# One scheme for all transposed projections: wide hi/lo matmuls in longer runs, with the two PSUM halves summed at evacuation

A Trainium2 kernel in Tile, reviewed for correctness before it was run.

## The reference

~~~python
import jax
import jax.numpy as jnp
from jax import lax
import numpy as np
D_MODEL = 1024
BATCH = 1
SEQ = 256
DEPTH = 2
N_EVEN = (DEPTH + 1) // 2
N_ODD = DEPTH // 2
D_FF = 2816
RMS_EPS = 1e-6
MIX_WIDTH = D_MODEL
GMLP_WIDTH = MIX_WIDTH // 2
GMLP_GROUPS = 4
GMLP_GROUP_DIM = GMLP_WIDTH // GMLP_GROUPS
GMLP_CHUNK = 128
MOBA_WIDTH = MIX_WIDTH - GMLP_WIDTH
MOBA_HEAD_DIM = 128
MOBA_HEADS = MOBA_WIDTH // MOBA_HEAD_DIM
MOBA_BLOCK = 256
MOBA_TOPK = 3
MOBA_Q_CHUNK = 64
ROPE_THETA = 500000.0
ROT_DIM = MOBA_HEAD_DIM // 4
HYB_IN_WIDTH = 2 * GMLP_WIDTH + 3 * MOBA_WIDTH
CONV_WIDTH = 3
CONV_DIM = D_MODEL
NEG_INF = -1e30
kernel_name = 'hybrid_gmlp_moba_shortconv_macaron'
def rms_norm(x, g):
    xf = x.astype(jnp.float32)
    y = xf * lax.rsqrt(jnp.mean(xf * xf, axis=-1, keepdims=True) + RMS_EPS)
    return (y * g.astype(jnp.float32)).astype(x.dtype)
def swiglu(x, w_gate, w_up, w_down):
    return (jax.nn.silu(x @ w_gate) * (x @ w_up)) @ w_down
def partial_rotary(x, positions):
    half = ROT_DIM // 2
    inv_freq = ROPE_THETA ** (-jnp.arange(half, dtype=jnp.float32) / half)
    ang = positions.astype(jnp.float32)[..., None] * inv_freq
    cos = jnp.cos(ang)[:, :, None, :]
    sin = jnp.sin(ang)[:, :, None, :]
    xf = x.astype(jnp.float32)
    x1, x2, rest = xf[..., :half], xf[..., half:ROT_DIM], xf[..., ROT_DIM:]
    out = jnp.concatenate([x1 * cos - x2 * sin, x2 * cos + x1 * sin, rest], axis=-1)
    return out.astype(x.dtype)
def chunked_gmlp(u, v, v_norm, w_s, b_s):
    bsz, seq, _ = u.shape
    v = rms_norm(v, v_norm)
    v = v.reshape(bsz, seq // GMLP_CHUNK, GMLP_CHUNK, GMLP_GROUPS, GMLP_GROUP_DIM)
    causal = jnp.tril(jnp.ones((GMLP_CHUNK, GMLP_CHUNK), dtype=bool))
    w = jnp.where(causal, w_s, 0)
    mixed = jnp.einsum('gts,bnsgc->bntgc', w, v) + b_s.T[:, :, None]
    return u * mixed.reshape(bsz, seq, GMLP_WIDTH)
def moba_attention(q, k, v):
    bsz, seq, nh, hd = q.shape
    seq_p = -(-seq // MOBA_BLOCK) * MOBA_BLOCK
    pad = ((0, 0), (0, seq_p - seq), (0, 0), (0, 0))
    q, k, v = [jnp.pad(t, pad).transpose(0, 2, 1, 3) for t in (q, k, v)]
    nb = seq_p // MOBA_BLOCK
    k_blk = k.reshape(bsz, nh, nb, MOBA_BLOCK, hd)
    v_blk = v.reshape(bsz, nh, nb, MOBA_BLOCK, hd)
    k_mean = jnp.mean(k_blk.astype(jnp.float32), axis=3)
    n_sel = min(MOBA_TOPK, nb - 1)
    scale = hd ** -0.5
    nq = seq_p // MOBA_Q_CHUNK
    q_chunks = q.reshape(bsz, nh, nq, MOBA_Q_CHUNK, hd).transpose(2, 0, 1, 3, 4)
    gather_blocks = jax.vmap(jax.vmap(lambda blk, ix: blk[ix]))
    def one_chunk(args):
        qc, ci = args
        q0 = ci * MOBA_Q_CHUNK
        qblk = q0 // MOBA_BLOCK
        qpos = q0 + jnp.arange(MOBA_Q_CHUNK)
        qf = qc.astype(jnp.float32)
        k_own = lax.dynamic_index_in_dim(k_blk, qblk, axis=2, keepdims=False).astype(jnp.float32)
        v_own = lax.dynamic_index_in_dim(v_blk, qblk, axis=2, keepdims=False).astype(jnp.float32)
        kpos = qblk * MOBA_BLOCK + jnp.arange(MOBA_BLOCK)
        s_own = jnp.einsum('bhqd,bhkd->bhqk', qf, k_own) * scale
        s_own = jnp.where(kpos[None, :] <= qpos[:, None], s_own, NEG_INF)
        if n_sel > 0:
            gate = jnp.einsum('bhqd,bhnd->bhqn', qf, k_mean)
            gate = jnp.where(jnp.arange(nb) < qblk, gate, NEG_INF)
            _, sel = lax.top_k(gate, n_sel)
            valid = sel < qblk
            k_sel = gather_blocks(k_blk, sel).astype(jnp.float32)
            v_sel = gather_blocks(v_blk, sel).astype(jnp.float32)
            s_sel = jnp.einsum('bhqd,bhqnkd->bhqnk', qf, k_sel) * scale
            s_sel = jnp.where(valid[..., None], s_sel, NEG_INF)
            s_sel = s_sel.reshape(bsz, nh, MOBA_Q_CHUNK, n_sel * MOBA_BLOCK)
            p = jax.nn.softmax(jnp.concatenate([s_sel, s_own], axis=-1), axis=-1)
            p_sel = p[..., :n_sel * MOBA_BLOCK].reshape(bsz, nh, MOBA_Q_CHUNK, n_sel, MOBA_BLOCK)
            p_own = p[..., n_sel * MOBA_BLOCK:]
            out = (jnp.einsum('bhqnk,bhqnkd->bhqd', p_sel, v_sel)
                   + jnp.einsum('bhqk,bhkd->bhqd', p_own, v_own))
        else:
            p_own = jax.nn.softmax(s_own, axis=-1)
            out = jnp.einsum('bhqk,bhkd->bhqd', p_own, v_own)
        return out.astype(qc.dtype)
    out = lax.map(one_chunk, (q_chunks, jnp.arange(nq)))
    out = out.transpose(1, 0, 3, 2, 4).reshape(bsz, seq_p, nh, hd)[:, :seq]
    return out.reshape(bsz, seq, nh * hd)
def hybrid_ab_mixer(h, positions, w_in, v_norm, w_s, b_s, w_out):
    bsz, seq, _ = h.shape
    proj = h @ w_in
    cuts = [GMLP_WIDTH, 2 * GMLP_WIDTH, 2 * GMLP_WIDTH + MOBA_WIDTH, 2 * GMLP_WIDTH + 2 * MOBA_WIDTH]
    u, v_g, q, k, v = jnp.split(proj, cuts, axis=-1)
    a_out = chunked_gmlp(jax.nn.gelu(u), jax.nn.gelu(v_g), v_norm, w_s, b_s)
    heads = (bsz, seq, MOBA_HEADS, MOBA_HEAD_DIM)
    q = partial_rotary(q.reshape(heads), positions)
    k = partial_rotary(k.reshape(heads), positions)
    b_out = moba_attention(q, k, v.reshape(heads))
    return jnp.concatenate([a_out, b_out], axis=-1) @ w_out
def short_conv_mixer(h, w_in, conv_w, w_out):
    proj = h @ w_in
    b_gate, c_gate, xin = jnp.split(proj, 3, axis=-1)
    z = c_gate * xin
    y = lax.conv_general_dilated(z, conv_w[:, None, :], window_strides=(1,),
                                 padding=[(CONV_WIDTH - 1, 0)],
                                 dimension_numbers=('NWC', 'WIO', 'NWC'),
                                 feature_group_count=CONV_DIM)
    return (b_gate * y) @ w_out
def setup_inputs(seed: int = 0) -> dict:
    key = jax.random.key(seed)
    ks = jax.random.split(key, 16)
    def nrm(k, shape, fan_in):
        return jax.random.normal(k, shape, jnp.float32) * (fan_in ** -0.5)
    def gain(k, shape):
        return 1.0 + 0.02 * jax.random.normal(k, shape, jnp.float32)
    return {
        'x': jax.random.normal(ks[0], (BATCH, SEQ, D_MODEL), jnp.float32),
        'positions': jnp.broadcast_to(jnp.arange(SEQ, dtype=jnp.int32)[None, :], (BATCH, SEQ)),
        'ffn_norm': gain(ks[1], (DEPTH, 2, D_MODEL)),
        'ffn_w_gate': nrm(ks[2], (DEPTH, 2, D_MODEL, D_FF), D_MODEL),
        'ffn_w_up': nrm(ks[3], (DEPTH, 2, D_MODEL, D_FF), D_MODEL),
        'ffn_w_down': nrm(ks[4], (DEPTH, 2, D_FF, D_MODEL), D_FF),
        'mix_norm': gain(ks[5], (DEPTH, D_MODEL)),
        'hyb_w_in': nrm(ks[6], (N_EVEN, D_MODEL, HYB_IN_WIDTH), D_MODEL),
        'gmlp_v_norm': gain(ks[7], (N_EVEN, GMLP_WIDTH)),
        'gmlp_w_s': nrm(ks[8], (N_EVEN, GMLP_GROUPS, GMLP_CHUNK, GMLP_CHUNK), GMLP_CHUNK),
        'gmlp_b_s': 1.0 + 0.1 * jax.random.normal(ks[9], (N_EVEN, GMLP_GROUPS, GMLP_CHUNK), jnp.float32),
        'hyb_w_out': nrm(ks[10], (N_EVEN, MIX_WIDTH, D_MODEL), MIX_WIDTH),
        'conv_w_in': nrm(ks[11], (N_ODD, D_MODEL, 3 * CONV_DIM), D_MODEL),
        'conv_w': nrm(ks[12], (N_ODD, CONV_WIDTH, CONV_DIM), CONV_WIDTH),
        'conv_w_out': nrm(ks[13], (N_ODD, CONV_DIM, D_MODEL), CONV_DIM),
        'final_norm': gain(ks[14], (D_MODEL,)),
    }
def reference(x, positions, ffn_norm, ffn_w_gate, ffn_w_up, ffn_w_down, mix_norm,
              hyb_w_in, gmlp_v_norm, gmlp_w_s, gmlp_b_s, hyb_w_out,
              conv_w_in, conv_w, conv_w_out, final_norm):
    for layer in range(DEPTH):
        x = x + 0.5 * swiglu(rms_norm(x, ffn_norm[layer, 0]), ffn_w_gate[layer, 0],
                             ffn_w_up[layer, 0], ffn_w_down[layer, 0])
        h = rms_norm(x, mix_norm[layer])
        i = layer // 2
        if layer % 2 == 0:
            x = x + hybrid_ab_mixer(h, positions, hyb_w_in[i], gmlp_v_norm[i], gmlp_w_s[i],
                                    gmlp_b_s[i], hyb_w_out[i])
        else:
            x = x + short_conv_mixer(h, conv_w_in[i], conv_w[i], conv_w_out[i])
        x = x + 0.5 * swiglu(rms_norm(x, ffn_norm[layer, 1]), ffn_w_gate[layer, 1],
                             ffn_w_up[layer, 1], ffn_w_down[layer, 1])
    return rms_norm(x, final_norm)
_drawn_inputs = setup_inputs
def setup_inputs(seed=0):
    import zlib
    import numpy as np
    out = dict(_drawn_inputs(seed))
    spreads = {}
    factors = {'ffn_norm': 2.903, 'gmlp_v_norm': 24.603, 'final_norm': 8.257, 'gmlp_b_s': 3.157}
    for name, (base, spread) in spreads.items():
        noise = np.random.default_rng([zlib.crc32(name.encode()), seed]).standard_normal(out[name].shape)
        drawn = base * np.exp(spread * noise) if base else spread * noise
        out[name] = jnp.asarray(drawn.astype(out[name].dtype))
    for name, factor in factors.items():
        out[name] = (out[name] * factor).astype(out[name].dtype)
    return out
~~~

## The kernel before

This version passed the check below.

~~~python
import math
from contextlib import ExitStack
import numpy as np
import concourse.bass as bass
import concourse.tile as tile
from concourse import mybir
from concourse._compat import with_exitstack
F32 = mybir.dt.float32
FR = mybir.dt.float32r
I32 = mybir.dt.int32
AF = mybir.ActivationFunctionType
ALU = mybir.AluOpType
AX = mybir.AxisListType
PSUM = bass.MemoryType.PSUM
P = 128
S = 256
NT = S // P
D = 1024
KB = D // P
FF = 2816
FB = FF // P
EPS = 1e-6
H = 4
HD = 128
HALF = 16
NEG = -1e30
RAW_BUFS = 3
W_BUFS = 4
AHEAD = W_BUFS - 1
class Weights:
    def __init__(self, nc, pool, sources):
        self.nc, self.pool, self.src = nc, pool, sources
        self.loaded = self.highs = self.lows = self.used = 0
        self.raw, self.parts, self.queue = {}, {}, []
    def load_piece(self, i, s, e):
        src = self.src[i]
        _, a, b = src.shape
        if i not in self.raw:
            self.raw[i] = self.pool.tile([P, a, b], F32, tag="raw", bufs=RAW_BUFS, name=f"raw{i}")
            self.loaded = i + 1
        self.nc.sync.dma_start(self.raw[i][:, s:e], src[:, s:e])
    def load(self):
        while self.loaded < min(len(self.src), self.lows + RAW_BUFS):
            i = self.loaded
            self.load_piece(i, 0, self.src[i].shape[1])
    def part(self, i, tag):
        _, a, b = self.src[i].shape
        parts = self.parts.setdefault(i, {})
        if tag not in parts:
            parts[tag] = self.pool.tile([P, a, b], FR, tag=tag, bufs=W_BUFS, name=f"{tag}{i}")
        return parts[tag]
    def high(self, i, s, e):
        self.nc.scalar.activation(self.part(i, "whi")[:, s:e], self.raw[i][:, s:e], AF.Copy)
        self.highs = i + 1
    def low(self, i, s, e):
        hi, lo = self.part(i, "whi"), self.part(i, "wlo")
        self.nc.vector.tensor_tensor(lo[:, s:e], self.raw[i][:, s:e], hi[:, s:e].bitcast(F32), op=ALU.subtract)
        self.lows = i + 1
        if e == self.src[i].shape[1]:
            del self.raw[i]
            self.load()
    def afterwards(self, fn):
        self.queue.append(fn)
    def catch_up(self):
        n = min(len(self.src), self.used + AHEAD)
        while self.highs < n:
            self.high(self.highs, 0, self.src[self.highs].shape[1])
        self.flush(min(len(self.src), self.used + AHEAD - 1))
    def flush(self, n=None):
        while self.lows < (self.highs if n is None else n):
            self.low(self.lows, 0, self.src[self.lows].shape[1])
        queue, self.queue = self.queue, []
        for fn in queue:
            fn()
    def next(self, later=False):
        i = self.used
        self.used += 1
        if not later:
            self.catch_up()
        parts = self.parts.pop(i)
        return parts["whi"], parts["wlo"]
@with_exitstack
def block_kernel(ctx: ExitStack, tc: tile.TileContext, a, out):
    nc = tc.nc
    const = ctx.enter_context(tc.tile_pool(name="const", bufs=1))
    wpool = ctx.enter_context(tc.tile_pool(name="w", bufs=1))
    act = ctx.enter_context(tc.tile_pool(name="act", bufs=1))
    psum = ctx.enter_context(tc.tile_pool(name="psum", bufs=1, space=PSUM))
    ctx.enter_context(tc.manual_schedule())
    def ps():
        return psum.tile([P, 2, 512], F32, tag="ps", bufs=3, name="ps")
    def misc():
        return psum.tile([P, 512], F32, tag="misc", bufs=2, name="misc")
    def cols(w):
        return w.rearrange("(kb p) c -> p kb c", p=P)
    def ffn_sources(l, s, natural):
        g, u, d = (cols(a[n][l, s]) for n in ("ffn_w_gate", "ffn_w_up", "ffn_w_down"))
        for p in range(FB // 2):
            yield g[:, :, p * 256:(p + 1) * 256]
            yield u[:, :, p * 256:(p + 1) * 256]
        if natural:
            for c in range(2):
                for f in range(0, FB, 4):
                    yield d[:, f:min(f + 4, FB), c * 512:(c + 1) * 512]
        else:
            for dp in range(KB // 2):
                for f in range(0, FB, 8):
                    yield d[:, f:min(f + 8, FB), dp * 256:(dp + 1) * 256]
    def all_sources():
        yield from ffn_sources(0, 0, False)
        w = cols(a["hyb_w_in"][0])
        u = 0
        for c in (2, 3, 1, None, 4, None):
            if c is None:
                yield w[:, :, u * 256:(u + 1) * 256]
                u += 1
            else:
                for k in range(0, KB, 4):
                    yield w[:, k:k + 4, c * 512:(c + 1) * 512]
        w = cols(a["hyb_w_out"][0])
        for c in range(4):
            yield w[:, :, c * 256:(c + 1) * 256]
        yield from ffn_sources(0, 1, False)
        yield from ffn_sources(1, 0, False)
        w = cols(a["conv_w_in"][0])
        for c in range(4):
            for part in (1, 2, 0):
                yield w[:, :, part * 1024 + c * 256:part * 1024 + (c + 1) * 256]
        w = cols(a["conv_w_out"][0])
        for c in range(4):
            yield w[:, :, c * 256:(c + 1) * 256]
        yield from ffn_sources(1, 1, True)
    W = Weights(nc, wpool, list(all_sources()))
    ident = const.tile([P, P], F32, name="ident")
    nc.gpsimd.memset(ident, 0.0)
    nc.gpsimd.affine_select(out=ident, in_=ident, compare_op=ALU.not_equal, fill=1.0, base=0,
                            pattern=[[-1, P]], channel_multiplier=1)
    ones = const.tile([P, P], F32, name="ones")
    nc.vector.memset(ones, 1.0)
    causal = const.tile([P, NT * P], F32, name="causal")
    nc.gpsimd.memset(causal, 0.0)
    nc.gpsimd.affine_select(out=causal, in_=causal, compare_op=ALU.is_ge, fill=NEG, base=(NT - 1) * P,
                            pattern=[[-1, NT * P]], channel_multiplier=1)
    warm = const.tile([P, 1], F32, name="warm")
    gains = {}
    def gain_rows(dma, sources):
        rows = act.tile([P, P], F32, tag="rows", bufs=2, name="rows")
        nc.vector.memset(rows, 0.0)
        r0 = 0
        for _, v in sources:
            dma.dma_start(rows[r0:r0 + v.shape[0]], v)
            r0 += v.shape[0]
        def columns():
            m = misc()
            nc.tensor.transpose(m[:, :P], rows, ident)
            g = const.tile([P, r0], F32, name=f"gains_{sources[0][0]}")
            nc.vector.tensor_copy(g, m[:, :r0])
            c = 0
            for name, v in sources:
                gains[name] = g[:, c:c + v.shape[0]]
                c += v.shape[0]
        return columns
    def gain(name, i):
        return gains[name][:, i:i + 1]
    def mm_t(dst, w, x, start, stop):
        whi, wlo = w
        nc.tensor.matmul(dst, whi, x, start=start, stop=False, skip_group_check=True)
        nc.tensor.matmul(dst[:, :S], wlo, x[:, :S], start=False, stop=stop, skip_group_check=True)
    def mm_t2(dst, ws, xs, start, stop):
        for i, ((whi, _), x) in enumerate(zip(ws, xs)):
            nc.tensor.matmul(dst, whi, x, start=start and i == 0, stop=False, skip_group_check=True)
        for i, ((_, wlo), x) in enumerate(zip(ws, xs)):
            nc.tensor.matmul(dst[:, :S], wlo, x[:, :S], start=False, stop=stop and i == 1, skip_group_check=True)
    def mm_s(dst, w, x, start, stop):
        whi, wlo = w
        nc.tensor.matmul(dst[:, :S], whi, x[:, :S], start=start, stop=False, skip_group_check=True)
        nc.tensor.matmul(dst[:, :S], whi, x[:, S:], start=False, stop=False, skip_group_check=True)
        nc.tensor.matmul(dst[:, :S], wlo, x[:, :S], start=False, stop=stop, skip_group_check=True)
    def mm_n(dst, x, w, start, stop):
        (whi, wlo), (xhi, xlo) = w, x
        nc.tensor.matmul(dst, xhi, whi, start=start, stop=False, skip_group_check=True)
        nc.tensor.matmul(dst, xhi, wlo, start=False, stop=False, skip_group_check=True)
        nc.tensor.matmul(dst, xlo, whi, start=False, stop=stop, skip_group_check=True)
    def rsqrt(dst, src, scale, bias=EPS):
        n = src.shape[-1]
        def tmp(name, dtype=F32):
            return act.tile([P, n], dtype, tag=f"rs_{name}{n}", bufs=1, name=f"rs_{name}")
        v, h, q, z = tmp("v"), tmp("h", I32), tmp("q"), tmp("z")
        nc.vector.tensor_scalar(v, src, scale, bias, op0=ALU.mult, op1=ALU.add)
        nc.vector.tensor_scalar(h, v.bitcast(I32), 1, None, op0=ALU.logical_shift_right)
        nc.vector.tensor_scalar(h, h, -1.0, float(0x5F1FFFF9), op0=ALU.mult, op1=ALU.add)
        y = h.bitcast(F32)
        k = 0.375
        nc.vector.scalar_tensor_tensor(q, y, -0.703952253 * k, y, op0=ALU.mult, op1=ALU.mult)
        nc.vector.tensor_tensor(q, q, v, op=ALU.mult)
        nc.vector.scalar_tensor_tensor(z, q, 0.703952253 * 2.38924456 * k, y, op0=ALU.add, op1=ALU.mult)
        nc.vector.scalar_tensor_tensor(q, z, 1.0 / (k * k), z, op0=ALU.mult, op1=ALU.mult)
        nc.vector.tensor_tensor(q, q, v, op=ALU.mult)
        nc.vector.scalar_tensor_tensor(q, q, -10.0 / 3.0, q, op0=ALU.add, op1=ALU.mult)
        nc.vector.scalar_tensor_tensor(dst, q, 5.0, z, op0=ALU.add, op1=ALU.mult)
    def rsqrt_root(dst, src, scale, bias):
        v, q, y = (act.tile([P, 1], F32, tag=f"rr_{name}", bufs=1, name=f"rr_{name}") for name in "vqy")
        nc.scalar.activation(y, src, AF.Sqrt, scale=scale, bias=bias)
        nc.vector.tensor_scalar(v, src, scale, bias, op0=ALU.mult, op1=ALU.add)
        nc.vector.reciprocal(y, y)
        nc.vector.scalar_tensor_tensor(q, y, -0.5, y, op0=ALU.mult, op1=ALU.mult)
        nc.vector.tensor_tensor(q, q, v, op=ALU.mult)
        nc.vector.scalar_tensor_tensor(dst, q, 1.5, y, op0=ALU.add, op1=ALU.mult)
    def half(t, b):
        return t[:, b * S:(b + 1) * S]
    xT = [const.tile([P, 2 * S], F32, name=f"xT{c}") for c in range(KB // 2)]
    class Norm:
        def __init__(self, gain_of):
            self.gain_of = gain_of
            self.x = [None] * KB
            self.acc = act.tile([P, 2 * S], F32, tag="acc", bufs=1, name="acc")
            self.sums = self.rstd = self.rbc = None
        def parts(self, c, src):
            for b in range(2):
                d = 2 * c + b
                self.x[d] = act.tile([P, 2 * S], FR, tag=f"x{d}", name=f"x{d}")
                nc.scalar.activation(half(self.x[d], 0), half(src, b), AF.Copy, scale=self.gain_of(d))
            for b in range(2):
                d = 2 * c + b
                hi, lo = half(self.x[d], 0), half(self.x[d], 1)
                nc.vector.scalar_tensor_tensor(lo, half(src, b), self.gain_of(d), hi.bitcast(F32),
                                               op0=ALU.mult, op1=ALU.subtract)
        def squares(self, c):
            if c == 0:
                nc.scalar.activation(self.acc, xT[c], AF.Square)
            else:
                sq = act.tile([P, 2 * S], F32, tag="sq", bufs=2, name="sq")
                nc.scalar.activation(sq, xT[c], AF.Square)
                nc.vector.tensor_tensor(self.acc, self.acc, sq, op=ALU.add)
            if c == KB // 2 - 1:
                self.sums = act.tile([P, S], F32, tag="sums", bufs=1, name="sums")
                nc.vector.tensor_tensor(self.sums, half(self.acc, 0), half(self.acc, 1), op=ALU.add)
        def column(self):
            m = misc()
            for t in range(NT):
                nc.tensor.matmul(m[:, t:t + 1], self.sums[:, t * P:(t + 1) * P], ones[:, :1], start=True, stop=True)
            self.rstd = act.tile([P, NT], F32, tag="rstd", bufs=1, name="rstd")
            rsqrt(self.rstd, m[:, :NT], 1.0 / D)
        def broadcast(self):
            m = misc()
            nc.tensor.matmul(m[:, :S], ones, self.sums, start=True, stop=True)
            self.rbc = act.tile([P, 1, S], F32, tag="rbc", bufs=1, name="rbc")
            rsqrt(self.rbc[:, 0], m[:, :S], 1.0 / D)
            self.rbc2 = self.rbc.to_broadcast([P, 2, S])
    def residual(norm, y, scale, halves=2):
        for c in y:
            for b in range(halves):
                nc.vector.scalar_tensor_tensor(pair(xT[c]), y[c][:, :, b * S:(b + 1) * S], scale, pair(xT[c]),
                                               op0=ALU.mult, op1=ALU.add)
        for c in y:
            norm.parts(c, xT[c])
    def pair(t):
        return t.rearrange("p (b s) -> p b s", b=2)
    def big(name, dtype=F32):
        return act.tile([P, 2, 512], dtype, tag="h", bufs=11, name=name)
    def split(src, j, late=False):
        x = big(f"hx{j}", FR)
        hi, lo = x[:, :, :S], x[:, :, S:]
        nc.scalar.activation(hi, pair(src), AF.Copy)
        def low():
            nc.vector.tensor_tensor(lo, pair(src), hi.bitcast(F32), op=ALU.subtract)
        if late:
            W.afterwards(low)
        else:
            low()
        return [x[:, b] for b in range(2)]
    def copied(p, tag):
        r = act.tile([P, 2 * S], F32, tag=tag, bufs=2, name=tag)
        nc.scalar.activation(pair(r), p, AF.Copy)
        return r
    def added(p, tag):
        r = copied(p[:, :, S:], tag)
        nc.vector.tensor_tensor(pair(r), pair(r), p[:, :, :S], op=ALU.add)
        return r
    def by_token(x, row, tag):
        r = x if len(x.shape) == 2 else act.tile([P, 2 * S], F32, tag=tag, bufs=2, name=tag)
        nc.vector.tensor_tensor(pair(r), pair(x) if len(x.shape) == 2 else x, row.to_broadcast([P, 2, S]),
                                op=ALU.mult)
        return r
    def wcol(w, k, c):
        return w[0][:, k, c * P:(c + 1) * P], w[1][:, k, c * P:(c + 1) * P]
    def t_step(tiles, k, x, start, stop, mm=mm_t):
        for w, p in tiles:
            for b in range(2):
                mm(p[:, b], wcol(w, k, b), x, start, stop)
    def open_pairs(xs, order=range(KB), mm=mm_t):
        tiles = [(W.next(later=i > 0), ps()) for i in range(2)]
        W.flush()
        order = list(order)
        for k in order:
            t_step(tiles, k, xs[k], k == order[0], k == order[-1], mm)
        return [p for _, p in tiles]
    def t_pair(xs, mid=None, mm=mm_t):
        w, p = W.next(), ps()
        for b in range(2):
            if b and mid is not None:
                mid()
            if mm is mm_t:
                for k in range(0, len(xs), 2):
                    mm_t2(p[:, b], [wcol(w, k + i, b) for i in range(2)], xs[k:k + 2], k == 0, k + 2 == len(xs))
                continue
            for k in range(len(xs)):
                mm(p[:, b], wcol(w, k, b), xs[k], k == 0, k == len(xs) - 1)
        return p
    def out_projection(h, norm, order):
        ys = open_pairs(h, order, mm_s)
        W.catch_up()
        residual(norm, dict(enumerate(ys)), 1.0, 1)
        done = range(2)
        for c in range(2, KB // 2):
            y = t_pair(h, mm=mm_s)
            for d in done:
                norm.squares(d)
            residual(norm, {c: y}, 1.0, 1)
            done = [c]
        norm.squares(c)
    def ffn(norm, nxt, hooks=None, opened=None):
        h = []
        def gated(g, u):
            s, v = (by_token(x, norm.rbc, tag) for x, tag in ((g, "ev_g"), (u, "ev_u")))
            nc.scalar.activation(s, s, AF.Silu)
            nc.vector.tensor_tensor(v, s, v, op=ALU.mult)
            h.extend(split(v, len(h), True))
        def block_pair(p, tag):
            if not opened or p > 3:
                return added(t_pair(norm.x), tag)
            y = t_pair(norm.x, mm=mm_s)[:, :, :S]
            return copied(y, tag) if p == 1 else y
        if opened:
            g0, u0 = (copied(p[:, :, :S], tag) for p, tag in zip(opened, ("ev_g", "ev_u")))
        else:
            g0, u0 = (added(p, tag) for p, tag in zip(open_pairs(norm.x), ("ev_g", "ev_u")))
        W.catch_up()
        for p in range(1, FB // 2):
            g = block_pair(p, "ev_g")
            if p == 1:
                if opened:
                    W.flush()
                norm.broadcast()
                if not opened:
                    gated(g0, u0)
            u = block_pair(p, "ev_u")
            if p == 1 and opened:
                W.flush()
                gated(g0, u0)
            gated(g, u)
            if hooks and p in hooks:
                hooks[p]()
        if nxt is None:
            return h
        for c in range(KB // 2):
            y = ps()
            for f0 in range(0, FB, 8):
                w = W.next()
                for b in range(2):
                    for f in range(f0, min(f0 + 8, FB), 2):
                        mm_t2(y[:, b], [wcol(w, f + i - f0, b) for i in range(2)], h[f:f + 2], f == 0, f == FB - 2)
            residual(nxt, {c: y}, 0.5)
            nxt.squares(c)
        return None
    small = {}
    def load_small():
        small["turn"] = gain_rows(nc.sync, [
            ("mix", a["mix_norm"].rearrange("l (b p) -> (l b) p", p=P)),
            ("vn", a["gmlp_v_norm"].rearrange("l (b p) -> (l b) p", p=P)),
            ("cw", a["conv_w"].rearrange("l i (b p) -> (l i b) p", p=P))])
        pos = small["pos"] = const.tile([P, NT], I32, name="pos_i")
        nc.sync.dma_start(pos, a["positions"][0].rearrange("(t p) -> p t", p=P))
        invf = small["invf"] = const.tile([P, HALF], F32, name="invf")
        nc.sync.dma_start(invf, bass.AP(tensor=a["inv_freq"].tensor, offset=a["inv_freq"].offset,
                                        ap=[[0, P], [1, HALF]]))
        w_s = small["w"] = const.tile([P, H, P], F32, name="w_s")
        nc.sync.dma_start(w_s, a["gmlp_w_s"][0].rearrange("g t s -> t g s"))
        b_bc = small["b"] = const.tile([P, H, P], F32, name="b_bc")
        nc.sync.dma_start(b_bc, bass.AP(tensor=a["gmlp_b_s"].tensor, offset=a["gmlp_b_s"].offset,
                                        ap=[[0, P], [P, H], [1, P]]))
        nc.gpsimd.affine_select(out=w_s, in_=w_s, compare_op=ALU.is_ge, fill=0.0, base=0,
                                pattern=[[0, H], [-1, P]], channel_multiplier=1)
    def v3(x):
        return x.rearrange("p (t i) -> p t i", t=NT)
    def angles():
        n = NT * HALF
        def tmp(name):
            return const.tile([P, n], F32, name=name)
        posf = const.tile([P, NT, 1], F32, name="posf")
        nc.vector.tensor_copy(posf[:, :, 0], small["pos"])
        ang, k, kh, kl = tmp("ang"), tmp("ang_k"), tmp("ang_kh"), tmp("ang_kl")
        nc.vector.tensor_tensor(v3(ang), posf.to_broadcast([P, NT, HALF]),
                                small["invf"][:, None, :].to_broadcast([P, NT, HALF]), op=ALU.mult)
        big_c = 1.5 * 2.0 ** 23
        two_pi = 2.0 * math.pi
        c1 = math.floor(two_pi * 2 ** 9) / 2 ** 9
        c2 = math.floor((two_pi - c1) * 2 ** 21) / 2 ** 21
        c3 = two_pi - c1 - c2
        nc.vector.tensor_scalar(k, ang, 1.0 / two_pi, big_c, op0=ALU.mult, op1=ALU.add)
        nc.vector.tensor_scalar(k, k, -big_c, None, op0=ALU.add)
        nc.vector.tensor_scalar(kh, k, 2.0 ** -11, big_c, op0=ALU.mult, op1=ALU.add)
        nc.vector.tensor_scalar(kh, kh, -big_c, 2.0 ** 11, op0=ALU.add, op1=ALU.mult)
        nc.vector.tensor_tensor(kl, k, kh, op=ALU.subtract)
        for m, c in ((kh, c1), (kl, c1), (kh, c2), (kl, c2), (k, c3)):
            nc.vector.scalar_tensor_tensor(ang, m, -c, ang, op0=ALU.mult, op1=ALU.add)
        lim = 3.1415925
        nc.vector.tensor_scalar(ang, ang, lim, -lim, op0=ALU.min, op1=ALU.max)
        ng = tmp("ang_c")
        nc.vector.scalar_tensor_tensor(ng, ang, -1.0, ang, op0=ALU.mult, op1=ALU.max)
        nc.vector.tensor_scalar(ng, ng, -1.0, math.pi / 2, op0=ALU.mult, op1=ALU.add)
        small["ang"] = ang, ng
    def sines():
        ang, ng = small["ang"]
        sn, cs = (const.tile([P, NT * HALF], F32, name=name) for name in ("sin1", "cos1"))
        nc.scalar.activation(sn, ang, AF.Sin)
        nc.scalar.activation(cs, ng, AF.Sin)
        small["sc"] = sn, cs
    def tables():
        sn, cs = small["sc"]
        cc = const.tile([P, NT, 1, 2, HALF], F32, name="cos2")
        ss = const.tile([P, NT, 1, 2, HALF], F32, name="sin2")
        for j in range(2):
            nc.vector.tensor_copy(cc[:, :, 0, j], v3(cs))
        nc.vector.tensor_scalar(ss[:, :, 0, 0], v3(sn), -1.0, None, op0=ALU.mult)
        nc.vector.tensor_copy(ss[:, :, 0, 1], v3(sn))
        small["rot"] = cc, ss
    def turn_small():
        small["turn"]()
        wp = misc()
        for g in range(H):
            nc.tensor.transpose(wp[:, g * P:(g + 1) * P], small["w"][:, g], ident)
        w_t = small["wt"] = const.tile([P, H, P], F32, name="w_t")
        nc.scalar.activation(w_t.rearrange("p g t -> p (g t)"), wp, AF.Copy)
    turn = gain_rows(nc.scalar, [("ffn", a["ffn_norm"].rearrange("l s (b p) -> (l s b) p", p=P))])
    nc.scalar.activation(warm, ones[:, :1], AF.Silu)
    xin = act.tile([P, NT, D], F32, tag="xn", bufs=1, name="xin")
    x_src = a["x"][0].rearrange("(t p) d -> p t d", p=P)
    def load_x(c):
        nc.sync.dma_start(xin[:, :, c * S:(c + 1) * S], x_src[:, :, c * S:(c + 1) * S])
    load_x(0)
    for c in range(KB // 2):
        W.load_piece(0, 2 * c, 2 * c + 2)
        for j in ((1,), (2, 3), (), ())[c]:
            load_x(j)
        W.load_piece(1, 2 * c, 2 * c + 2)
    W.load_piece(2, 0, KB)
    m = misc()
    for _ in range(6):
        nc.tensor.matmul(m[:, :P], ones, ones, start=True, stop=True)
    turn()
    norm = Norm(lambda d: gain("ffn", d))
    turned = []
    def turn_x(c, p):
        for b in range(2):
            for t in range(NT):
                nc.tensor.transpose(p[:, b * S + t * P:b * S + (t + 1) * P],
                                    xin[:, t, (2 * c + b) * P:(2 * c + b + 1) * P], ident)
        turned.append(p)
    def prepare(c):
        s, e = 2 * c, 2 * c + 2
        W.high(0, s, e)
        W.low(0, s, e)
        norm.parts(c, turned[c])
        W.high(1, s, e)
        W.low(1, s, e)
    for c in range(2):
        turn_x(c, misc())
        prepare(c)
    opened = [(tuple(W.part(i, tag) for tag in ("whi", "wlo")), ps()) for i in range(2)]
    for k in range(KB):
        t_step(opened, k, norm.x[k], k == 0, k == KB - 1, mm_s)
        if k == 1:
            p = ps()
            for c in range(2, KB // 2):
                turn_x(c, p[:, c - 2])
            for c in range(2, KB // 2):
                prepare(c)
    for _ in opened:
        W.next(later=True)
    for c in (2, 3):
        nc.vector.tensor_copy(xT[c], turned[c])
    W.high(2, 0, KB)
    W.low(2, 0, KB)
    for c in (0, 1):
        nc.scalar.activation(xT[c], turned[c], AF.Copy)
    for c in range(KB // 2):
        norm.squares(c)
    W.high(3, 0, KB)
    W.low(3, 0, KB)
    def start_hybrid():
        sines()
        turn_small()
    nxt = Norm(lambda d: gain("mix", d))
    ffn(norm, nxt, {5: load_small, 7: angles, 8: start_hybrid, 9: tables}, [p for _, p in opened])
    norm = nxt
    def project(mid=None):
        p = ps()
        for c in range(2):
            w = W.next()
            for kk in range(4):
                k = 4 * c + kk
                for t in range(NT):
                    mm_n(p[:, t], tuple(half(norm.x[k], j)[:, t * P:(t + 1) * P] for j in range(2)),
                         (w[0][:, kk], w[1][:, kk]), k == 0, k == KB - 1)
            if c == 0 and mid is not None:
                mid()
        return p
    def scaled(p, name, func=AF.Copy):
        r = big(name)
        for t in range(NT):
            nc.scalar.activation(r[:, t], p[:, t], func, scale=norm.rstd[:, t:t + 1])
        return [r[:, t] for t in range(NT)]
    def rotary(xs):
        cc, ss = small["rot"]
        for t, x in enumerate(xs):
            v = x.rearrange("p (h e) -> p h e", h=H)
            rot = v[:, :, :2 * HALF].rearrange("p h (j i) -> p h j i", j=2)
            ta = act.tile([P, H, 2, HALF], F32, tag="rot_a", bufs=2, name="rot_a")
            tb = act.tile([P, H, 2, HALF], F32, tag="rot_b", bufs=2, name="rot_b")
            nc.vector.tensor_tensor(ta, rot, cc[:, t].to_broadcast([P, H, 2, HALF]), op=ALU.mult)
            for j in range(2):
                nc.vector.tensor_tensor(tb[:, :, j], rot[:, :, 1 - j], ss[:, t, :, j].to_broadcast([P, H, HALF]),
                                        op=ALU.mult)
            nc.vector.tensor_tensor(rot, ta, tb, op=ALU.add)
    def heads_t(xs, name):
        r, p = big(name), ps()
        for t, x in enumerate(xs):
            for h in range(H):
                nc.tensor.transpose(p[:, t, h * P:(h + 1) * P], x[:, h * P:(h + 1) * P], ident)
        for t in range(NT):
            nc.scalar.activation(r[:, t], p[:, t], AF.Copy)
        return [r[:, t] for t in range(NT)]
    q_ps = project()
    norm.column()
    state = {}
    def take_q():
        state["q"] = scaled(q_ps, "q")
        rotary(state["q"])
    k_ps = project(take_q)
    norm.broadcast()
    def take_k():
        state["k"] = scaled(k_ps, "k")
        rotary(state["k"])
        state["qt"] = heads_t(state["q"], "qT")
    vg_ps = project(take_k)
    q_t, k_t = state["qt"], heads_t(state["k"], "kT")
    vg = scaled(vg_ps, "vg", AF.Gelu_apprx_tanh)
    ssq = act.tile([P, NT], F32, tag="ssq", name="ssq")
    for t in range(NT):
        junk = act.tile([P, 512], F32, tag="ev_g", bufs=2, name="junk")
        nc.scalar.activation(junk, vg[t], AF.Square, accum_out=ssq[:, t:t + 1])
    groups = []
    sc = HD ** -0.5
    def scores():
        s0p, s1p = misc(), ps()
        pr0, pr1 = big("prob0"), big("prob1")
        for h in range(H):
            hs = slice(h * P, (h + 1) * P)
            nc.tensor.matmul(s0p[:, hs], q_t[0][:, hs], k_t[0][:, hs], start=True, stop=True)
        for h in range(H):
            hs = slice(h * P, (h + 1) * P)
            for t in range(NT):
                o = (h % 2) * S + t * P
                nc.tensor.matmul(s1p[:, h // 2, o:o + P], q_t[1][:, hs], k_t[t][:, hs], start=True, stop=True)
        for pr, sp, t, n in ((pr0[:, 0], s0p, 0, 4), (pr1[:, 0], s1p[:, 0], 1, 2), (pr1[:, 1], s1p[:, 1], 1, 2)):
            keys = (t + 1) * P
            pr = pr.rearrange("p (h k) -> p h k", h=n)
            nc.vector.tensor_tensor(pr, sp.rearrange("p (h k) -> p h k", h=n),
                                    causal[:, None, (NT - 1 - t) * P:].to_broadcast([P, n, keys]), op=ALU.add)
            mx = act.tile([P, H], F32, tag="mx", bufs=3, name="mx")
            sm = act.tile([P, H], F32, tag="sm", bufs=3, name="sm")
            nc.vector.tensor_reduce(mx[:, :n], pr, axis=AX.X, op=ALU.max)
            nc.vector.tensor_scalar(mx[:, :n], mx[:, :n], -sc, None, op0=ALU.mult)
            for h in range(n):
                nc.scalar.activation(pr[:, h], pr[:, h], AF.Exp, bias=mx[:, h:h + 1], scale=sc,
                                     accum_out=sm[:, h:h + 1])
            groups.append((t, n, pr, sm))
        r2 = act.tile([P, NT], F32, tag="vrstd", name="vrstd")
        rsqrt(r2, ssq, 1.0 / 512)
        for t in range(NT):
            nc.vector.tensor_scalar(vg[t], vg[t], r2[:, t:t + 1], None, op0=ALU.mult)
    def normalize():
        for t, n, pr, sm in groups:
            nc.vector.reciprocal(sm[:, :n], sm[:, :n])
            nc.vector.tensor_tensor(pr, pr, sm[:, :n, None].to_broadcast([P, n, (t + 1) * P]), op=ALU.mult)
    def gate(p):
        u = act.tile([P, 2 * S], F32, tag="ev_u", bufs=2, name="u")
        nc.vector.tensor_tensor(pair(u), p[:, :, :S], norm.rbc2, op=ALU.mult)
        nc.scalar.activation(u, u, AF.Gelu_apprx_tanh)
        return u
    def gated(c, u):
        nc.vector.tensor_tensor(mixed[c], mixed[c], u, op=ALU.mult)
        return split(mixed[c], f"c{c}")
    u_ps = t_pair(norm.x, scores, mm=mm_s)
    u0 = gate(u_ps)
    normalize()
    v_ps = project()
    v_sb = scaled(v_ps, "v")
    pt_ab, pt_c = big("pt_ab"), big("pt_c")
    pt_a = [pt_ab[:, c].rearrange("p (h k) -> p h k", h=2) for c in range(2)]
    pt_b = pt_c[:, 0].rearrange("p (h k) -> p h k", h=H)
    p = misc()
    for h in range(H):
        nc.tensor.transpose(p[:, h * P:(h + 1) * P], groups[0][2][:, h], ident)
    for c in range(2):
        nc.vector.tensor_copy(pt_a[c][:, :, :P], p[:, c * S:(c + 1) * S].rearrange("p (h k) -> p h k", h=2))
    p = ps()
    for c in range(2):
        for kt in range(NT):
            for h in range(2):
                o = (2 * kt + h) * P
                nc.tensor.transpose(p[:, c, o:o + P], groups[1 + c][2][:, h, kt * P:(kt + 1) * P], ident)
    for c in range(2):
        nc.scalar.activation(pt_a[c][:, :, P:], p[:, c, :S].rearrange("p (h k) -> p h k", h=2), AF.Copy)
        nc.scalar.activation(pt_b[:, 2 * c:2 * c + 2], p[:, c, S:].rearrange("p (h k) -> p h k", h=2), AF.Copy)
    mixed = []
    def mix():
        ms, m_ps = big("mixed"), ps()
        for c in range(2):
            p = m_ps[:, c]
            for b in range(2):
                g = 2 * c + b
                for n in range(NT):
                    o = b * S + n * P
                    nc.tensor.matmul(p[:, o:o + P], vg[n][:, g * P:(g + 1) * P], small["wt"][:, g],
                                     start=True, stop=True)
        for c in range(2):
            p, m = m_ps[:, c], ms[:, c]
            for b in range(2):
                g = 2 * c + b
                nc.vector.scalar_tensor_tensor(
                    half(m, b).rearrange("p (n t) -> p n t", n=NT), half(p, b).rearrange("p (n t) -> p n t", n=NT),
                    gain("vn", g), small["b"][:, g:g + 1].to_broadcast([P, NT, P]), op0=ALU.mult, op1=ALU.add)
            mixed.append(m)
    heads = []
    def attend():
        o_ps = [misc(), misc()]
        for c in range(2):
            p = o_ps[c]
            for b in range(2):
                h = 2 * c + b
                hs = slice(h * P, (h + 1) * P)
                nc.tensor.matmul(half(p, b), v_sb[0][:, hs], pt_a[c][:, b], start=True, stop=False)
                nc.tensor.matmul(p[:, b * S + P:(b + 1) * S], v_sb[1][:, hs], pt_b[:, h], start=False, stop=True)
        for c in range(2):
            heads.extend(split(o_ps[c], f"c{c + 2}"))
    u_ps = t_pair(norm.x, mix, mm=mm_s)
    cat = gated(0, u0)
    attend()
    cat += gated(1, gate(u_ps)) + heads
    nxt = Norm(lambda d: gain("ffn", KB + d))
    out_projection(cat, nxt, (0, 1, 4, 5, 6, 7, 2, 3))
    norm = nxt
    nxt = Norm(lambda d: gain("ffn", 2 * KB + d))
    ffn(norm, nxt)
    norm = nxt
    nxt = Norm(lambda d: gain("mix", KB + d))
    ffn(norm, nxt)
    norm = nxt
    conv = []
    def convolve(c, cp, xp, r2):
        z = act.tile([P, 2, S + 2], F32, tag="z", bufs=2, name="z")
        nc.vector.memset(z[:, :, 0:2], 0.0)
        y = by_token(cp, r2, "ev_g")
        nc.vector.tensor_tensor(z[:, :, 2:], xp, pair(y), op=ALU.mult)
        for b in range(2):
            d = 2 * c + b
            nc.scalar.activation(half(y, b), z[:, b, 2:], AF.Copy, scale=gain("cw", 2 * KB + d))
        for i in (1, 0):
            for b in range(2):
                d = 2 * c + b
                nc.vector.scalar_tensor_tensor(half(y, b), z[:, b, i:i + S], gain("cw", i * KB + d), half(y, b),
                                               op0=ALU.mult, op1=ALU.add)
        nc.vector.tensor_tensor(pair(y), pair(y), norm.rbc2, op=ALU.mult)
        return y
    def conv_pair():
        return t_pair(norm.x, mm=mm_s)[:, :, :S]
    first = []
    for p, tag in zip(open_pairs(norm.x, mm=mm_s), ("ev_g", "ev_u")):
        first.append(copied(p[:, :, :S], tag))
    W.catch_up()
    cp, xp = first[0], pair(first[1])
    bp = pair(copied(conv_pair(), "ev_u"))
    W.flush()
    norm.broadcast()
    r2bc = act.tile([P, S], F32, tag=f"rs_v{S}", bufs=1, name="r2bc")[:, None, :]
    nc.vector.tensor_tensor(r2bc, norm.rbc, norm.rbc, op=ALU.mult)
    for c in range(KB // 2):
        if c == 0:
            cn = copied(conv_pair(), "ev_g")
            W.flush()
            y = convolve(c, cp, xp, r2bc)
        nc.vector.tensor_tensor(pair(y), bp, pair(y), op=ALU.mult)
        conv += split(y, f"v{c}")
        if c < KB // 2 - 1:
            cp, xp = cn if c == 0 else conv_pair(), conv_pair()
            y = convolve(c + 1, cp, xp, r2bc)
            bp = conv_pair()
    nxt = Norm(lambda d: gain("ffn", 3 * KB + d))
    out_projection(conv, nxt, range(KB))
    norm = nxt
    xn = act.tile([P, NT, D], F32, tag="xn", bufs=1, name="xn")
    g_bc = const.tile([P, D], F32, name="g_bc")
    def load_final():
        nc.sync.dma_start(g_bc, bass.AP(tensor=a["final_norm"].tensor, offset=a["final_norm"].offset,
                                        ap=[[0, P], [1, D]]))
    def back():
        for c in range(2):
            p2 = ps()
            for t in range(NT):
                p = p2[:, t]
                for j in range(4):
                    src = xT[2 * c + j // 2][:, (j % 2) * S + t * P:(j % 2) * S + (t + 1) * P]
                    nc.tensor.transpose(p[:, j * P:(j + 1) * P], src, ident)
            for t in range(NT):
                p = p2[:, t]
                nc.vector.tensor_copy(xn[:, t, c * 512:(c + 1) * 512], p)
    h = ffn(norm, None, {3: load_final, 5: back})
    def down(y, w, f0, fs, t, lo, hi):
        ts_ = slice(t * P, (t + 1) * P)
        for f in fs:
            mm_n(y, tuple(half(h[f], j)[:, ts_] for j in range(2)), (w[0][:, f - f0, lo:hi], w[1][:, f - f0, lo:hi]),
                 f == 0, f == FB - 1)
    def finish(y, t, lo, hi, part):
        o = xn[:, t, lo:hi]
        nc.vector.scalar_tensor_tensor(o, y, 0.5, o, op0=ALU.mult, op1=ALU.add)
        junk = act.tile([P, 512], F32, tag="ev_g", bufs=2, name="junk")
        nc.scalar.activation(junk[:, :hi - lo], o, AF.Square, accum_out=part)
    def gained(t, lo, hi):
        nc.vector.tensor_tensor(xn[:, t, lo:hi], xn[:, t, lo:hi], g_bc[:, lo:hi], op=ALU.mult)
    sums = [act.tile([P, 4], F32, tag="ssq_f", bufs=2, name=f"ssq_f{t}") for t in range(NT)]
    base = [act.tile([P, 1], F32, tag="base", bufs=2, name=f"base{t}") for t in range(NT)]
    rf = [act.tile([P, 1], F32, tag="rfin", bufs=2, name=f"rfin{t}") for t in range(NT)]
    blocks = [range(f, min(f + 4, FB)) for f in range(0, FB, 4)]
    p0, p1 = ps(), ps()
    y0 = [p0[:, t] for t in range(NT)]
    for fs in blocks:
        w = W.next()
        for t in range(NT):
            down(y0[t], w, fs[0], fs, t, 0, 512)
    y1 = [[(p1[:, 0], 512, 1024)], [(misc(), 512, 768), (misc(), 768, 1024)]]
    for fs in blocks[:2]:
        w = W.next()
        if fs[0] == 0:
            for t in range(NT):
                finish(y0[t], t, 0, 512, sums[t][:, 0:1])
                nc.vector.tensor_scalar(base[t], sums[t][:, 0:1], 1.0 / D, EPS, op0=ALU.mult, op1=ALU.add)
                gained(t, 0, 512)
        for t in range(NT):
            for y, lo, hi in y1[t]:
                down(y[:, :hi - lo], w, fs[0], fs, t, lo - 512, hi - 512)
    last = [(fs, W.next()) for fs in blocks[2:]]
    for t in range(NT):
        for j, (y, lo, hi) in enumerate(y1[t]):
            y = y[:, :hi - lo]
            for fs, w in last:
                down(y, w, fs[0], fs, t, lo - 512, hi - 512)
            finish(y, t, lo, hi, sums[t][:, 1 + j:2 + j])
            if hi < D:
                nc.vector.scalar_tensor_tensor(base[t], sums[t][:, 1 + j:2 + j], 1.0 / D, base[t],
                                               op0=ALU.mult, op1=ALU.add)
                gained(t, lo, hi)
            else:
                rsqrt_root(rf[t], sums[t][:, 1 + j:2 + j], 1.0 / D, base[t])
                o = act.tile([P, 512], F32, tag="sq", bufs=2, name="out_a")
                nc.scalar.activation(o, xn[:, t, :512], AF.Copy, scale=rf[t])
                nc.sync.dma_start(out[0, t * P:(t + 1) * P, :512], o)
                o = act.tile([P, 512], F32, tag="ev_u", bufs=2, name="out_b")
                if lo > 512:
                    nc.vector.tensor_scalar(o[:, :lo - 512], xn[:, t, 512:lo], rf[t], None, op0=ALU.mult)
                nc.vector.scalar_tensor_tensor(o[:, lo - 512:], xn[:, t, lo:], rf[t], g_bc[:, lo:],
                                               op0=ALU.mult, op1=ALU.mult)
                nc.scalar.dma_start(out[0, t * P:(t + 1) * P, 512:], o)
_INS = ["x", "positions", "ffn_norm", "ffn_w_gate", "ffn_w_up", "ffn_w_down", "mix_norm", "hyb_w_in", "gmlp_v_norm",
        "gmlp_w_s", "gmlp_b_s", "hyb_w_out", "conv_w_in", "conv_w", "conv_w_out", "final_norm"]
def kernel(**inputs):
    import concourse.bacc as bacc
    from concourse.bass_utils import run_bass_kernel_spmd
    nc = bacc.Bacc("TRN2", target_bir_lowering=False, num_devices=1)
    arrays, args = {}, {}
    def give(name, v):
        arrays[f"in_{name}"] = v
        args[name] = nc.dram_tensor(f"in_{name}", v.shape, mybir.dt.from_np(v.dtype), kind="ExternalInput").ap()
    for name in _INS:
        give(name, np.ascontiguousarray(inputs[name]))
    give("inv_freq", (500000.0 ** (-np.arange(HALF) / HALF)).astype(np.float32))
    out = nc.dram_tensor("out", (1, S, D), F32, kind="ExternalOutput").ap()
    with tile.TileContext(nc) as tc:
        block_kernel(tc, args, out)
    r = run_bass_kernel_spmd(nc, [arrays], core_ids=[0])
    return r.results[0]["out"]
~~~

## The change

The kernel had two ways to form a split-precision transposed product. One made three narrow matmuls per block; the other made one 512-column matmul over the hi and lo activations plus one narrow low-weight matmul, with the halves added afterwards. The change drops the narrow form and uses the wide form everywhere: the opening of the first FFN, the gMLP gate, the conv projections and both output projections. It also replaces the two-block helper by `mm_run`, which issues every high-weight matmul of its run first and then every low-weight one. The aim is fewer TensorE instructions and one evacuation path, `added`, or a two-half `residual`.

~~~diff
--- before.py
+++ after.py
@@ -165,18 +165,15 @@
     def mm_t(dst, w, x, start, stop):
         whi, wlo = w
         nc.tensor.matmul(dst, whi, x, start=start, stop=False, skip_group_check=True)
         nc.tensor.matmul(dst[:, :S], wlo, x[:, :S], start=False, stop=stop, skip_group_check=True)
-    def mm_t2(dst, ws, xs, start, stop):
+    def mm_run(dst, ws, xs, start, stop):
+        n = len(xs)
         for i, ((whi, _), x) in enumerate(zip(ws, xs)):
             nc.tensor.matmul(dst, whi, x, start=start and i == 0, stop=False, skip_group_check=True)
         for i, ((_, wlo), x) in enumerate(zip(ws, xs)):
-            nc.tensor.matmul(dst[:, :S], wlo, x[:, :S], start=False, stop=stop and i == 1, skip_group_check=True)
-    def mm_s(dst, w, x, start, stop):
-        whi, wlo = w
-        nc.tensor.matmul(dst[:, :S], whi, x[:, :S], start=start, stop=False, skip_group_check=True)
-        nc.tensor.matmul(dst[:, :S], whi, x[:, S:], start=False, stop=False, skip_group_check=True)
-        nc.tensor.matmul(dst[:, :S], wlo, x[:, :S], start=False, stop=stop, skip_group_check=True)
+            nc.tensor.matmul(dst[:, :S], wlo, x[:, :S], start=False, stop=stop and i == n - 1,
+                             skip_group_check=True)
     def mm_n(dst, x, w, start, stop):
         (whi, wlo), (xhi, xlo) = w, x
         nc.tensor.matmul(dst, xhi, whi, start=start, stop=False, skip_group_check=True)
         nc.tensor.matmul(dst, xhi, wlo, start=False, stop=False, skip_group_check=True)
@@ -246,11 +243,11 @@
             nc.tensor.matmul(m[:, :S], ones, self.sums, start=True, stop=True)
             self.rbc = act.tile([P, 1, S], F32, tag="rbc", bufs=1, name="rbc")
             rsqrt(self.rbc[:, 0], m[:, :S], 1.0 / D)
             self.rbc2 = self.rbc.to_broadcast([P, 2, S])
-    def residual(norm, y, scale, halves=2):
+    def residual(norm, y, scale):
         for c in y:
-            for b in range(halves):
+            for b in range(2):
                 nc.vector.scalar_tensor_tensor(pair(xT[c]), y[c][:, :, b * S:(b + 1) * S], scale, pair(xT[c]),
                                                op0=ALU.mult, op1=ALU.add)
         for c in y:
             norm.parts(c, xT[c])
@@ -283,41 +280,36 @@
                                 op=ALU.mult)
         return r
     def wcol(w, k, c):
         return w[0][:, k, c * P:(c + 1) * P], w[1][:, k, c * P:(c + 1) * P]
-    def t_step(tiles, k, x, start, stop, mm=mm_t):
+    def t_step(tiles, k, x, start, stop):
         for w, p in tiles:
             for b in range(2):
-                mm(p[:, b], wcol(w, k, b), x, start, stop)
-    def open_pairs(xs, order=range(KB), mm=mm_t):
+                mm_t(p[:, b], wcol(w, k, b), x, start, stop)
+    def open_pairs(xs, order=range(KB)):
         tiles = [(W.next(later=i > 0), ps()) for i in range(2)]
         W.flush()
         order = list(order)
         for k in order:
-            t_step(tiles, k, xs[k], k == order[0], k == order[-1], mm)
+            t_step(tiles, k, xs[k], k == order[0], k == order[-1])
         return [p for _, p in tiles]
-    def t_pair(xs, mid=None, mm=mm_t):
+    def t_pair(xs, mid=None):
         w, p = W.next(), ps()
         for b in range(2):
             if b and mid is not None:
                 mid()
-            if mm is mm_t:
-                for k in range(0, len(xs), 2):
-                    mm_t2(p[:, b], [wcol(w, k + i, b) for i in range(2)], xs[k:k + 2], k == 0, k + 2 == len(xs))
-                continue
-            for k in range(len(xs)):
-                mm(p[:, b], wcol(w, k, b), xs[k], k == 0, k == len(xs) - 1)
+            mm_run(p[:, b], [wcol(w, k, b) for k in range(len(xs))], xs, True, True)
         return p
     def out_projection(h, norm, order):
-        ys = open_pairs(h, order, mm_s)
+        ys = open_pairs(h, order)
         W.catch_up()
-        residual(norm, dict(enumerate(ys)), 1.0, 1)
+        residual(norm, dict(enumerate(ys)), 1.0)
         done = range(2)
         for c in range(2, KB // 2):
-            y = t_pair(h, mm=mm_s)
+            y = t_pair(h)
             for d in done:
                 norm.squares(d)
-            residual(norm, {c: y}, 1.0, 1)
+            residual(norm, {c: y}, 1.0)
             done = [c]
         norm.squares(c)
     def ffn(norm, nxt, hooks=None, opened=None):
         h = []
@@ -325,27 +317,19 @@
             s, v = (by_token(x, norm.rbc, tag) for x, tag in ((g, "ev_g"), (u, "ev_u")))
             nc.scalar.activation(s, s, AF.Silu)
             nc.vector.tensor_tensor(v, s, v, op=ALU.mult)
             h.extend(split(v, len(h), True))
-        def block_pair(p, tag):
-            if not opened or p > 3:
-                return added(t_pair(norm.x), tag)
-            y = t_pair(norm.x, mm=mm_s)[:, :, :S]
-            return copied(y, tag) if p == 1 else y
-        if opened:
-            g0, u0 = (copied(p[:, :, :S], tag) for p, tag in zip(opened, ("ev_g", "ev_u")))
-        else:
-            g0, u0 = (added(p, tag) for p, tag in zip(open_pairs(norm.x), ("ev_g", "ev_u")))
+        g0, u0 = (added(p, tag) for p, tag in zip(opened or open_pairs(norm.x), ("ev_g", "ev_u")))
         W.catch_up()
         for p in range(1, FB // 2):
-            g = block_pair(p, "ev_g")
+            g = added(t_pair(norm.x), "ev_g")
             if p == 1:
                 if opened:
                     W.flush()
                 norm.broadcast()
                 if not opened:
                     gated(g0, u0)
-            u = block_pair(p, "ev_u")
+            u = added(t_pair(norm.x), "ev_u")
             if p == 1 and opened:
                 W.flush()
                 gated(g0, u0)
             gated(g, u)
@@ -357,10 +341,10 @@
             y = ps()
             for f0 in range(0, FB, 8):
                 w = W.next()
                 for b in range(2):
-                    for f in range(f0, min(f0 + 8, FB), 2):
-                        mm_t2(y[:, b], [wcol(w, f + i - f0, b) for i in range(2)], h[f:f + 2], f == 0, f == FB - 2)
+                    n = min(8, FB - f0)
+                    mm_run(y[:, b], [wcol(w, i, b) for i in range(n)], h[f0:f0 + n], f0 == 0, f0 + n == FB)
             residual(nxt, {c: y}, 0.5)
             nxt.squares(c)
         return None
     small = {}
@@ -468,9 +452,9 @@
         turn_x(c, misc())
         prepare(c)
     opened = [(tuple(W.part(i, tag) for tag in ("whi", "wlo")), ps()) for i in range(2)]
     for k in range(KB):
-        t_step(opened, k, norm.x[k], k == 0, k == KB - 1, mm_s)
+        t_step(opened, k, norm.x[k], k == 0, k == KB - 1)
         if k == 1:
             p = ps()
             for c in range(2, KB // 2):
                 turn_x(c, p[:, c - 2])
@@ -584,16 +568,15 @@
         for t, n, pr, sm in groups:
             nc.vector.reciprocal(sm[:, :n], sm[:, :n])
             nc.vector.tensor_tensor(pr, pr, sm[:, :n, None].to_broadcast([P, n, (t + 1) * P]), op=ALU.mult)
     def gate(p):
-        u = act.tile([P, 2 * S], F32, tag="ev_u", bufs=2, name="u")
-        nc.vector.tensor_tensor(pair(u), p[:, :, :S], norm.rbc2, op=ALU.mult)
+        u = by_token(added(p, "ev_u"), norm.rbc, "ev_u")
         nc.scalar.activation(u, u, AF.Gelu_apprx_tanh)
         return u
     def gated(c, u):
         nc.vector.tensor_tensor(mixed[c], mixed[c], u, op=ALU.mult)
         return split(mixed[c], f"c{c}")
-    u_ps = t_pair(norm.x, scores, mm=mm_s)
+    u_ps = t_pair(norm.x, scores)
     u0 = gate(u_ps)
     normalize()
     v_ps = project()
     v_sb = scaled(v_ps, "v")
@@ -644,9 +627,9 @@
                 nc.tensor.matmul(half(p, b), v_sb[0][:, hs], pt_a[c][:, b], start=True, stop=False)
                 nc.tensor.matmul(p[:, b * S + P:(b + 1) * S], v_sb[1][:, hs], pt_b[:, h], start=False, stop=True)
         for c in range(2):
             heads.extend(split(o_ps[c], f"c{c + 2}"))
-    u_ps = t_pair(norm.x, mix, mm=mm_s)
+    u_ps = t_pair(norm.x, mix)
     cat = gated(0, u0)
     attend()
     cat += gated(1, gate(u_ps)) + heads
     nxt = Norm(lambda d: gain("ffn", KB + d))
@@ -662,9 +645,9 @@
     def convolve(c, cp, xp, r2):
         z = act.tile([P, 2, S + 2], F32, tag="z", bufs=2, name="z")
         nc.vector.memset(z[:, :, 0:2], 0.0)
         y = by_token(cp, r2, "ev_g")
-        nc.vector.tensor_tensor(z[:, :, 2:], xp, pair(y), op=ALU.mult)
+        nc.vector.tensor_tensor(z[:, :, 2:], pair(xp), pair(y), op=ALU.mult)
         for b in range(2):
             d = 2 * c + b
             nc.scalar.activation(half(y, b), z[:, b, 2:], AF.Copy, scale=gain("cw", 2 * KB + d))
         for i in (1, 0):
@@ -673,31 +656,28 @@
                 nc.vector.scalar_tensor_tensor(half(y, b), z[:, b, i:i + S], gain("cw", i * KB + d), half(y, b),
                                                op0=ALU.mult, op1=ALU.add)
         nc.vector.tensor_tensor(pair(y), pair(y), norm.rbc2, op=ALU.mult)
         return y
-    def conv_pair():
-        return t_pair(norm.x, mm=mm_s)[:, :, :S]
-    first = []
-    for p, tag in zip(open_pairs(norm.x, mm=mm_s), ("ev_g", "ev_u")):
-        first.append(copied(p[:, :, :S], tag))
+    def conv_pair(tag):
+        return added(t_pair(norm.x), tag)
+    cp, xp = (added(p, tag) for p, tag in zip(open_pairs(norm.x), ("ev_g", "ev_u")))
     W.catch_up()
-    cp, xp = first[0], pair(first[1])
-    bp = pair(copied(conv_pair(), "ev_u"))
+    bp = conv_pair("ev_u")
     W.flush()
     norm.broadcast()
     r2bc = act.tile([P, S], F32, tag=f"rs_v{S}", bufs=1, name="r2bc")[:, None, :]
     nc.vector.tensor_tensor(r2bc, norm.rbc, norm.rbc, op=ALU.mult)
     for c in range(KB // 2):
         if c == 0:
-            cn = copied(conv_pair(), "ev_g")
+            cn = conv_pair("ev_g")
             W.flush()
             y = convolve(c, cp, xp, r2bc)
-        nc.vector.tensor_tensor(pair(y), bp, pair(y), op=ALU.mult)
+        nc.vector.tensor_tensor(y, bp, y, op=ALU.mult)
         conv += split(y, f"v{c}")
         if c < KB // 2 - 1:
-            cp, xp = cn if c == 0 else conv_pair(), conv_pair()
+            cp, xp = cn if c == 0 else conv_pair("ev_g"), conv_pair("ev_u")
             y = convolve(c + 1, cp, xp, r2bc)
-            bp = conv_pair()
+            bp = conv_pair("ev_u")
     nxt = Norm(lambda d: gain("ffn", 3 * KB + d))
     out_projection(conv, nxt, range(KB))
     norm = nxt
     xn = act.tile([P, NT, D], F32, tag="xn", bufs=1, name="xn")
~~~

## The check

The check is the build for the chip, then a run in the instruction-level simulator with its race detector on. The run must end, and the outputs must be finite and agree with the reference within bounds. The ways it can end:

A. it passes
B. a data race: two accesses to the same memory (SBUF, PSUM or DRAM) that nothing orders, a PSUM bank conflict among them
C. a semaphore race: a wait that different increments can meet, or an increment or clear that is not ordered with a wait and can change what the wait sees
D. deadlock or hang: instructions wait on each other for ever, whether the build finds the cycle, the simulator stops, or the run times out
E. NaN or inf turns up in an output or on the way
F. wrong values: finite, but they differ from the reference by more than the check allows
G. a read of memory that was never written or still holds another tile's data, or an access out of bounds
H. the build refuses the kernel: no space, an operand or instruction that the hardware rules do not allow, or a check of the builder such as low-precision accumulation
I. the chip stops the program with an error

## The review, before the run

The main risk is a consumer that still reads only `[:, :, :S]`. The hi×lo term now sits in columns `S:` and would be lost there. Each producer of the wide form, with its consumer:

- `opened` and `open_pairs` in `ffn`: `added(p, tag)` copies `p[:, :, S:]` and adds `p[:, :, :S]`.
- Later FFN pairs: `added(t_pair(norm.x), ...)`.
- `gate`: `by_token(added(p, "ev_u"), norm.rbc, "ev_u")`.
- Conv: the first pair through `added`, the rest through `conv_pair(tag)`, which is `added`.
- `out_projection` and the FFN down projection: `residual` now always runs `for b in range(2)`.

No half is dropped or counted twice. No call to `mm_s`, `mm_t2`, `block_pair` or `conv_pair()` without a tag remains, and no `mm=` argument is left.

**PSUM accumulation.** The destination `p[:, b]` is 512 fp32, exactly one bank, the limit that the Trainium skill's "PSUM — Partial Sum Buffer" gives for one matmul. The only start is `start and i == 0`, on a high matmul over all 512 columns. Every later write, including the low ones to `dst[:, :S]`, therefore accumulates on written columns. Each bank holds one group, so the bank-wide clear that page describes harms nothing. In the down projection, `f0` = 0, 8, 16 gives `n` = 8, 8, 6. Start falls at `f0 == 0` and stop at 16+6 = 22 = `FB`. Columns `S:` end without a stop flag, as they already did in the passing version's `mm_t` and `mm_t2`.

**Operands.** `norm.x[d]` is `[P, 512]` with hi then lo. `split` returns `x[:, b]` with the same layout. Both halves are written before use; a late low is run by `flush` inside the next `W.next()`, before any matmul that streams it.

**PSUM slots.** `ps` uses 3×2 banks and `misc` uses 2, eight in all. The prologue holds two opened tiles plus one for the turned input, three in total. `t_pair(norm.x, scores)` holds `u_ps` and `s1p`. In `out_projection` the fourth tile waits for `residual` of the first, which comes earlier in program order.

**SBUF slots.** This place deserves the least trust, because `ev_g` and `ev_u` have two slots each and the conv loop now puts every operand there.

- `ev_u` runs xp0, bp0, xp1, bp1, and so on. xp1 needs xp0, last read in `convolve(0)`. bp1 needs bp0, last read by `tensor_tensor(y, bp, y)` in trip 0. Both reads are issued earlier, and later trips repeat this.
- `ev_g` runs cp0, cn, cp2, cp3. `by_token` works in place on a 2-D input, so y0 is cp0. `split(y, ...)` is not late here, so y0 is finished before cp2 is written, and cn before cp3.
- First FFN: g0 and g fill `ev_g`, u0 and u fill `ev_u`. Deferred lows on u0 and u run in the `W.next()` of p = 2, before slots are reused.
- Hybrid: u0 and the second gate output take two `ev_u` slots, as before.

**Weights.** The order of `W.next`, `catch_up` and `flush` is unchanged. The highest high part is index `used + 2`, reusing the slot of `used - 2`, whose matmuls are already issued. Postponing the low matmuls within one `mm_run` does not move them past the next `W.next()`.

**Shapes and engine rules.** `convolve` now takes `pair(xp)` of a 2-D tile. `tensor_tensor(y, bp, y)` is 2-D throughout. `added` gives VectorE one PSUM and one SBUF input. No new tag or larger tile appears, so space is unchanged.

**Numerics.** The same three products are summed in fp32, only in another order. Nothing new can overflow.

**Synchronisation.** There are no hand-written semaphores. The new PSUM reads use access patterns already present in the FFN path.

Chances: A 95%, B 0.5%, C 0.3%, D 1.2%, E 0.3%, F 1.2%, G 0.7%, H 0.7%, I 0.1%.
Forecast: A

## The result

The version passed the check. It also gave the right result on a Trainium2 chip.

## Which parts matter

Each of these was run through the same check:

- the change without its part at lines 250 to 298 (from `def residual(norm, y, scale, halves=2):`) of the kernel before: passed the check

## Why

The version passed the check and gave the right result on a Trainium2 chip. What keeps it right is read from the code.

**Both halves reach every result.** The wide form puts hi×hi and lo×hi weight products in columns `:S` and the product of high weight and low activation in columns `S:`. Every consumer that used to read only `[:, :, :S]` was changed with its producer. The FFN opening, `gate` and `conv_pair` go through `added`, which runs `r = copied(p[:, :, S:], tag)` and then adds `p[:, :, :S]`. The output projections use `residual` with `for b in range(2):`. One consumer left on `[:, :, :S]` would have lost a correction term. Whether that loss exceeds the bound was not run.

**Accumulation.** In `mm_run` the only start is `start=start and i == 0`, on a 512-column high matmul, so every column of the bank is written before a low matmul adds to it. With a start on every high matmul, each would overwrite the earlier sums. The old `stop and i == 1` assumed pairs, and the new `i == n - 1` follows the run length. In the down projection `n = min(8, FB - f0)` gives 8, 8, 6, so `f0 + n == FB` holds only at 16 + 6 = 22. A fixed 8 would have indexed past the six blocks of the last weight tile.

**Two engines on one PSUM bank.** `added` reads the bank with ScalarE and then with VectorE. The VectorE instruction also reads `r`, which the ScalarE copy wrote, so the data dependence orders the two reads. The next matmul into that bank belongs to a later tile of the slot and waits for both reads.

**Slots of `ev_g` and `ev_u` in the conv.** Each tag has two slots.

- `ev_u` receives xp0, bp0, xp1, bp1 and so on. The read of xp0 in `convolve(c, cp, xp, r2bc)` and the read of bp0 in `nc.vector.tensor_tensor(y, bp, y, op=ALU.mult)` both precede the write of their successors.
- `ev_g` receives cp0, cn, cp2, cp3. `by_token` works in place on a 2-D input, so y takes no third slot, and `split(y, f"v{c}")` is not late, so its reads come before cp2 is written.

If `cn` had been given `"ev_u"`, it would have been the third tile there. It would have waited for xp0, whose last reader, `convolve`, stands later in the code. Unless the scheduler may move `convolve` ahead of that write, it is a deadlock over slots, which the build finds (not run).

**Slots in the first FFN.** The late lows read u0 and u. They run in the `W.next()` at the start of the next trip's first `t_pair`, before `added` writes a new `ev_u` tile.

**PSUM tiles.** Three `ps` slots suffice in `out_projection`. The fourth tile reuses the first one's slot, and `residual(norm, dict(enumerate(ys)), 1.0)` has already been issued.

**What the evidence does not settle.** The run without lines 250 to 298 also passed. It keeps the defaults `halves=2` and `mm=mm_t`, and the changed callers pass neither argument. By reading, it therefore issues the same matmuls and the same two-half residual. By that reading this part is only tidying, and the run, which still uses the wide form, does not isolate it. No run isolates `mm_run`, the conv slots or the changed summation order, and no margin to the bound and no timing is shown.

## On a chip

A simulator pass alone would leave open the chip's own float32r rounding and real engine timing. A collision on a PSUM bank, which the Trainium skill's "PSUM — Partial Sum Buffer" says can return wrong data, is among the races that the check already looks for. Here the result states that the version also gave the right values on a Trainium2 chip, so the doubt about rounding and timing is answered for the inputs used; whether the change saves time there is not shown.

## The review in hindsight

The forecast was right. The deciding step was listing each producer of the wide form beside its consumer and finding that "No half is dropped or counted twice", followed by the count of `ev_g` and `ev_u` tiles through the conv trips. The choice of those two slots per tag as the least trusted place was sound, since the conv loop puts six more tiles on `ev_u` than before.

There is one thin spot. `gate` and the conv pairs formerly had several PSUM tiles read by VectorE alone. Through `added` they are now read by ScalarE and VectorE from the same bank. The review closed this with "The new PSUM reads use access patterns already present in the FFN path" and did not name the ordering. The line `nc.vector.tensor_tensor(pair(r), pair(r), p[:, :, :S], op=ALU.add)` closes it directly, because it consumes the `r` that the ScalarE copy produced.

The review also did not note that the default arguments make part of the diff inert, which the run without lines 250 to 298 bears out.

## What to carry to other kernels

When a change moves part of a sum into other PSUM columns, pair every producer with its consumer and check that each one reads all the columns. When operands stop being read straight from PSUM and are copied into a small rotating tag, write down the tiles of that tag in code order and check that each slot's last reader comes before its next writer. When two engines now read one PSUM bank, find the instruction that orders them; the Trainium skill's "PSUM — Partial Sum Buffer" counts even a read against a read as a collision.
